# A change to a kernel

A Trainium2 kernel in Tile. Each change is traced through the code before it is run; then its result is given, and at the end why.

## The inputs

From the reference program:

~~~python
D_MODEL = 1024
BATCH = 1
SEQ = 512
DEPTH = 2
CTX_LEN = 256
GRID_W = 64
FOURIER_WIDTH = D_MODEL // 4
N_FOURIER_HEADS = 4
FOURIER_HEAD_DIM = FOURIER_WIDTH // N_FOURIER_HEADS
V_HEAD_DIM = 64
QK_NOPE_DIM = 64
QK_ROPE_DIM = 32
QK_HEAD_DIM = QK_NOPE_DIM + QK_ROPE_DIM
N_MLA_HEADS = (D_MODEL - FOURIER_WIDTH) // V_HEAD_DIM
MLA_WIDTH = N_MLA_HEADS * V_HEAD_DIM
Q_LORA_RANK = 384
KV_LORA_RANK = 128
MIX_WIDTH = FOURIER_WIDTH + MLA_WIDTH
IN_PROJ_WIDTH = FOURIER_WIDTH + Q_LORA_RANK + KV_LORA_RANK + QK_ROPE_DIM
D_FF = 2816
CONV_WIDTH = 3
ROPE_THETA = 10000.0
NORM_EPS = 1e-6
Q_BLOCK = 128
SOFTMAX_SCALE = QK_HEAD_DIM ** -0.5
N_MOD = 6
kernel_name = "hybrid_fourier_mla_convffn_dit"
_drawn_inputs = setup_inputs
def setup_inputs(seed: int = 0) -> dict:
    key = jax.random.key(seed)
    ks = jax.random.split(key, 24)
    f32 = jnp.float32
    def nrm(k, shape, scale):
        return jax.random.normal(k, shape, f32) * scale
    def gain(k, shape):
        return 1.0 + 0.02 * jax.random.normal(k, shape, f32)
    L, D = DEPTH, D_MODEL
    return {
        "x": jax.random.normal(ks[0], (BATCH, SEQ, D), f32),
        "c": jax.random.normal(ks[1], (BATCH, D), f32),
        "ctx": jax.random.normal(ks[2], (BATCH, CTX_LEN, D), f32),
        "c_ctx": jax.random.normal(ks[3], (D,), f32),
        "w_ada": nrm(ks[4], (L, D, N_MOD * D), 0.5 * D ** -0.5),
        "b_ada": nrm(ks[5], (L, N_MOD * D), 0.02),
        "g_mix": gain(ks[6], (L, D)),
        "w_in": nrm(ks[7], (L, D, IN_PROJ_WIDTH), D ** -0.5),
        "w_fourier": nrm(ks[8], (L, FOURIER_WIDTH, FOURIER_WIDTH), FOURIER_WIDTH ** -0.5),
        "b_fourier": nrm(ks[9], (L, FOURIER_WIDTH), 0.02),
        "g_q_a": gain(ks[10], (L, Q_LORA_RANK)),
        "w_q_b": nrm(ks[11], (L, Q_LORA_RANK, N_MLA_HEADS * QK_HEAD_DIM), Q_LORA_RANK ** -0.5),
        "g_kv_a": gain(ks[12], (L, KV_LORA_RANK)),
        "w_kv_b": nrm(ks[13], (L, KV_LORA_RANK, N_MLA_HEADS * (QK_NOPE_DIM + V_HEAD_DIM)), KV_LORA_RANK ** -0.5),
        "w_out": nrm(ks[14], (L, MIX_WIDTH, D), MIX_WIDTH ** -0.5),
        "g_ffn": gain(ks[15], (L, D)),
        "w_up": nrm(ks[16], (L, D, 2 * D_FF), D ** -0.5),
        "w_dw": nrm(ks[17], (L, CONV_WIDTH, 2 * D_FF), CONV_WIDTH ** -0.5),
        "b_dw": nrm(ks[18], (L, 2 * D_FF), 0.02),
        "w_down": nrm(ks[19], (L, D_FF, D), D_FF ** -0.5),
        "g_final": gain(ks[20], (D,)),
    }
def setup_inputs(seed=0):
    import zlib
    import numpy as np
    out = dict(_drawn_inputs(seed))
    spreads = {}
    factors = {'ctx': 4.223,
     'g_mix': 8.0,
     'b_fourier': 8.0,
     'g_q_a': 8.0,
     'g_kv_a': 8.0,
     'g_ffn': 6.201,
     'b_dw': 6.966,
     'g_final': 2.95}
    for name, (base, spread) in spreads.items():
        noise = np.random.default_rng([zlib.crc32(name.encode()), seed]).standard_normal(out[name].shape)
        drawn = base * np.exp(spread * noise) if base else spread * noise
        out[name] = __import__('jax').numpy.asarray(drawn.astype(out[name].dtype))
    for name, factor in factors.items():
        out[name] = (out[name] * factor).astype(out[name].dtype)
    return out
~~~

## The kernel

This version passes the check below. Parts that the changes do not touch are left out, as marked.

~~~python
from contextlib import ExitStack
import numpy as np
import concourse.bass as bass
from concourse import mybir
from concourse.masks import make_identity
F32 = mybir.dt.float32
F32R = mybir.dt.float32r
AF = mybir.ActivationFunctionType
ALU = mybir.AluOpType
AX = mybir.AxisListType
DRAM = bass.MemoryType.DRAM
PSUM = bass.MemoryType.PSUM
P = 128
D = 1024
KD = D // P
NL, NC, NT = 512, 256, 768
DEPTH = 2
# ... lines 18 to 20 left out
ROPE = 32
QK = 96
NH = 12
NPAIR = NH // 2
QR = 384
D_FF = 2816
NFF = D_FF // P
EPS = 1e-6
SM_SCALE = float(QK ** -0.5)
THETA = 10000.0
# ... lines 31 to 38 stand in the diff
    return ap.bitcast(F32)
def bc(ap, n):
    return ap.unsqueeze(len(ap.shape)).to_broadcast(list(ap.shape) + [n])
class Emit:
    def __init__(self, ctx, tc, A):
        self.tc, self.nc, self.A = tc, tc.nc, A
        nc = self.nc
        e = ctx.enter_context
        self.cp = e(tc.tile_pool(name="cp", bufs=1))
        self.sb = e(tc.tile_pool(name="sb", bufs=1))
# ... lines 49 to 74 stand in the diff
            nc.scalar.copy(out=h, in_=x)
        elif heng == "dve":
            nc.vector.tensor_copy(out=h, in_=x)
        else:
            nc.gpsimd.tensor_scalar(out=h, in0=x, scalar1=1.0, scalar2=1.0, op0=ALU.mult, op1=ALU.mult)
        eng = nc.vector if leng == "dve" else nc.gpsimd
        eng.tensor_tensor(out=l, in0=x, in1=f(h), op=ALU.subtract)
    def mm3(self, out, w, x, start, stop):
        mm = self.nc.tensor.matmul
        (wh, wl), (xh, xl) = w, x
        mm(out, wh, xh, start=start, stop=False)
        mm(out, wh, xl, start=False, stop=False)
        mm(out, wl, xh, start=False, stop=stop)
    def consts(self):
        nc, A = self.nc, self.A
        cp = self.cp
        self.cc = cp.tile([P, KD, 2], F32, name="cc")
        nc.sync.dma_start(out=self.cc, in_=A["c2"])
        self.sc = cp.tile([P, KD, 32], F32, name="sc")
        nc.vector.memset(self.sc, 0.0)
        nc.scalar.activation(out=self.sc[:, :, 0:2], in_=self.cc, func=AF.Silu)
        self.vec = []
        self.mod = []
        self.A1 = []
        self.A2 = []
        self.gq = []
        for l in range(DEPTH):
            self.vec.append(cp.tile([P, NVEC], F32, name=f"vec{l}"))
            self.mod.append(cp.tile([P, 48, 2], F32, name=f"mod{l}"))
            self.A1.append(cp.tile([P, KD, 2], F32, name=f"a1_{l}"))
            self.A2.append(cp.tile([P, KD, 2], F32, name=f"a2_{l}"))
            self.gq.append(cp.tile([P, 3], F32, name=f"gq{l}"))
        nc.sync.dma_start(out=self.vec[0], in_=A["vec"][0])
        self.ident = cp.tile([P, P], F32, name="ident")
        make_identity(nc, self.ident)
# ... lines 110 to 112 left out
        nc.vector.memset(self.sel, 0.0)
        for g in range(4):
            nc.vector.memset(self.sel[32 * g:32 * g + 1, :], 1.0)
    def late_consts(self):
        nc, A, cp = self.nc, self.A, self.cp
        self.rope = cp.tile([P, 2, NL], F32, name="rope")
        nc.sync.dma_start(out=self.rope, in_=A["rope"])
        nc.sync.dma_start(out=self.vec[1], in_=A["vec"][1])
        self.gfin = cp.tile([P, KD], F32, name="gfin")
# ... lines 122 to 150 stand in the diff
        acc, nk, i = st
        g = i % 4
        n = sq.shape[-1]
        self.nc.tensor.matmul(acc[32 * g:32 * g + 32, :n], self.ones, sq, start=i < 4, stop=i + 4 >= nk)
        st[2] += 1
    def stat_end(self, st, cnt, n):
# ... lines 157 to 168 stand in the diff
        nc.vector.scalar_tensor_tensor(out=u, in0=s, scalar=-0.5 / cnt, in1=u, op0=ALU.mult, op1=ALU.mult)
        nc.vector.scalar_tensor_tensor(out=y, in0=u, scalar=1.5, in1=y, op0=ALU.add, op1=ALU.mult)
        return y
    def norm_apply(self, x, rstd, seg, a, b, s, H):
        nc = self.nc
        lo, hi = seg
        n = hi - lo
        for k in range(KD):
            v = self.t("p")[:, :n]
            nc.vector.scalar_tensor_tensor(out=v, in0=x[k][:, lo:hi], scalar=a[:, k, s:s + 1], in1=rstd, op0=ALU.mult, op1=ALU.mult)
            h, l = H[k]
            nc.scalar.activation(out=h[:, lo:hi], in_=v, func=AF.Identity, bias=b[:, k, s:s + 1])
            nc.vector.scalar_tensor_tensor(out=l[:, lo:hi], in0=v, scalar=b[:, k, s:s + 1], in1=f(h)[:, lo:hi], op0=ALU.add, op1=ALU.subtract)
    def norm_x(self, x, seg):
        lo, hi = seg
        st = self.stat_begin(KD)
        for k in range(KD):
            self.sq_add(st, x[k][:, lo:hi])
        return self.stat_end(st, D, hi - lo)
    def sq_add(self, st, xk):
        sq = self.t("p")[:, :xk.shape[-1]]
        self.nc.scalar.activation(out=sq, in_=xk, func=AF.Square)
        self.stat_add(st, sq)
    def hl(self, tag):
        return self.t(tag, F32R), self.t(tag, F32R)
    def xs(self, p, lo, hi):
# ... lines 195 to 272 stand in the diff
            for i, r in enumerate(raws):
                h, l = outs[i]
                nc.vector.scalar_tensor_tensor(out=r[:, lo:hi], in0=r[:, lo:hi], scalar=g[:, i:i + 1], in1=y, op0=ALU.mult, op1=ALU.mult)
# ... lines 276 to 284 stand in the diff
        nc.vector.tensor_tensor(out=raw[:, :NL], in0=raw[:, :NL], in1=sh[:, :NL], op=ALU.add)
    def fourier(self, l, U, segs, mix):
        nc, A = self.nc, self.A
# ... lines 288 to 294 stand in the diff
            half = n // 2 + 2
            tabs = []
            src = A["dft_l"] if lo == 0 else A["dft_x"]
# ... lines 298 to 304 stand in the diff
            AB = []
            for i in range(tt):
# ... lines 307 to 313 stand in the diff
            for kt in range(2):
                ev, od = self.sm(), self.sm()
                for part, acc in ((0, ev), (1, od)):
                    c0 = kt * 256 + part * P
                    for i in range(tt):
                        self.mm3(acc[:, :half], self.xs(AB[i], c0, c0 + P), (tabs[i][0][:, part, :], tabs[i][1][:, part, :]), i == 0, i == tt - 1)
                hf = n // 2
                raw = self.t("p")[:, :n]
                od_s = self.t("p")[:, :half]
                nc.scalar.copy(out=od_s, in_=od[:, :half])
                nc.vector.tensor_tensor(out=raw[:, 0:hf + 1], in0=ev[:, 0:hf + 1], in1=od_s[:, 0:hf + 1], op=ALU.add)
                nc.vector.tensor_tensor(out=raw[:, n - 1:hf:-1], in0=ev[:, 1:hf], in1=od_s[:, 1:hf], op=ALU.subtract)
                h, lw = fT[kt]
                self.split(h[:, lo:hi], lw[:, lo:hi], raw)
        for m in range(2):
            w = self.weight(A["w_four"][l, m], 2, heng="pool", leng="pool")
# ... lines 330 to 336 stand in the diff
            nc.scalar.activation(out=h[:, :hi], in_=b[:, :hi], func=AF.Identity, bias=bias)
            nc.vector.scalar_tensor_tensor(out=lw[:, :hi], in0=b[:, :hi], scalar=bias, in1=f(h)[:, :hi], op0=ALU.add, op1=ALU.subtract)
    def attention(self, l, o, segs, mix, fillers):
# ... lines 340 to 349 stand in the diff
                nc.vector.tensor_tensor(out=lw[r, :], in0=kr[r, :], in1=f(h)[r, :], op=ALU.subtract)
# ... lines 351 to 365 stand in the diff
                h, lw = dst[j]
                src = b[64 * j:64 * j + 64, :n]
                nc.scalar.copy(out=h[0:64, :n], in_=src)
                nc.vector.tensor_tensor(out=lw[0:64, :n], in0=src, in1=f(h)[0:64, :n], op=ALU.subtract)
        ropeq = {}
        def project(p):
# ... lines 372 to 384 stand in the diff
                w = self.weight(A["w_q"][l, NPAIR + p // 2], 3, heng="pool", leng="pool")
# ... lines 386 to 395 stand in the diff
                ropeq["t"] = (rh, rl)
            for j in range(2):
                q0 = 32 * (2 * (p % 2) + j)
                for s in range(2):
                    nc.gpsimd.dma_start(out=Q[p][j][s][64:96, :nq], in_=ropeq["t"][s][q0:q0 + 32, :nq])
        def scores(p, qt):
            q0 = qt * P
            Pn = []
            k0, nk = (0, NT) if q0 < NL else (NL, NC)
            for j in range(2):
                kh, kl = K[2 * (p % 2) + j]
                qh, ql = Q[p][j]
                if nk == NT:
                    b = self.big()
                    ranges = ((0, 512), (512, 768))
                else:
                    b = self.sm()
                    ranges = ((0, 256),)
                for lo, hi in ranges:
                    self.mm3(b[:, lo:hi], (qh[:QK, q0:q0 + P], ql[:QK, q0:q0 + P]), (kh[:QK, k0 + lo:k0 + hi], kl[:QK, k0 + lo:k0 + hi]), True, True)
                st = self.sb.tile([P, 4], F32, name=self.nm("st"), tag="st", bufs=6)
                nc.vector.tensor_reduce(out=st[:, 0:1], in_=b[:, :nk], axis=AX.X, op=ALU.max, negate=True)
                e = self.t("p")
                nc.scalar.activation(out=e[:, :nk], in_=b[:, :nk], func=AF.Exp, bias=st[:, 0:1], accum_out=st[:, 1:2])
                nc.vector.reciprocal(out=st[:, 2:3], in_=st[:, 1:2])
                nc.gpsimd.tensor_scalar(out=e[:, :nk], in0=e[:, :nk], scalar1=st[:, 2:3], scalar2=1.0, op0=ALU.mult, op1=ALU.mult)
                Pn.append(e)
            return p, qt, Pn, k0 // P, nk // P
        def av(u):
            p, qt, Pn, t0, nt = u
# ... lines 426 to 432 stand in the diff
                    for i in range(i0, i1):
                        nc.tensor.transpose(out=tp[:, (i - i0) * P:(i - i0 + 1) * P], in_=Pn[j][:, i * P:(i + 1) * P], identity=self.ident)
                    eng = nc.scalar.copy if i0 == 0 else nc.vector.tensor_copy
                    eng(out=pt[:, i0 * P:i1 * P], in_=tp[:, :(i1 - i0) * P])
                PT.append(pt)
            acc = self.sm()
            for i in range(nt):
                for j in range(2):
                    hd = (2 * p + j) * HD
                    nc.tensor.matmul(acc[64 * j:64 * j + 64, :P], V[t0 + i][:, hd:hd + HD], PT[j][:, i * P:(i + 1) * P], start=i == 0, stop=i == nt - 1)
            h, lw = mix[2 + p]
# ... lines 444 to 467 stand in the diff
            for (lo, hi), src in zip(segs, srcs):
                self.nc.sync.dma_start(out=x[k][:, lo:hi], in_=src[:, k, :])
        return x
    def strm(self, lo):
        return 0 if lo < NL else 1
    def w_out(self, l, mix, x, segs):
        nc = self.nc
        rstds = []
        for lo, hi in segs:
            n = hi - lo
            s = self.strm(lo)
            st = self.stat_begin(KD)
            for m in range(KD):
# ... lines 481 to 515 stand in the diff
            nc.vector.tensor_tensor(out=ys[1][:, :nt], in0=ys[0][:, :nt], in1=ys[1][:, :nt], op=ALU.mult)
            h, lw = self.t("q", F32R), self.t("k", F32R)
            self.split(h[:, :nt], lw[:, :nt], ys[1][:, :nt])
            G[i] = (h, lw)
        def down(g0, g1, dsegs, last):
            outs = []
            for sg in dsegs:
                lo, hi = sg[0][0], sg[-1][1]
                st = self.stat_begin(KD) if last else None
                for m in range(KD):
                    w = self.weight(self.A["w_down"][l, m, :, g0:g1, :], g1 - g0)
                    for s0, s1 in sg:
# ... lines 528 to 534 stand in the diff
                        if last:
                            self.sq_add(st, xm)
                if last:
                    outs.append(self.stat_end(st, D, hi - lo))
            return outs
        nxt = 0
# ... lines 541 to 547 stand in the diff
            if lastg:
                while fillers:
                    fillers.pop(0)()
                return down(g0, g1, [[s] for s in segs], True)
            down(g0, g1, [streams], False)
# ... lines 553 to 562 stand in the diff
            first = l == 0
            segs = [LAT, CTX] if first else [LAT]
            H = [self.hl("H") for _ in range(KD)]
            for s, sg in enumerate((LAT, CTX)):
                self.norm_apply(x, rstd[s], sg, self.A1[l], self.mod[l][:, 0:8, :], s, H)
            if not first:
                spill = self.dr.tile([P, KD, NL], F32, name="spill")
                for k in range(KD):
# ... lines 571 to 592 stand in the diff
    ang = 2.0 * np.pi * (i % n) / n
    sc = 1.0 / np.sqrt(n)
    t = np.stack([np.cos(ang) * sc, np.sin(ang) * sc], axis=1)
    t[:, :, n // 2 + 1:] = 0.0
    return t.astype(np.float32).reshape(n // P, P, 2, half)
def hl_const(t):
    h = ((t.view(np.uint32) + np.uint32(0x800)) & np.uint32(0xFFFFF000)).view(np.float32)
    return np.ascontiguousarray(np.stack([h, t - h]))
def shape_constants():
    k = np.arange(HD)
    ang = 2.0 * np.pi * ((k[:, None] * k[None, :]) % HD) / HD
    c = np.zeros((P, 256), np.float64)
    for g in range(2):
        s = slice(64 * g, 64 * g + 64)
        c[s, 64 * g:64 * g + 64] = np.cos(ang) / np.sqrt(HD)
        c[s, 128 + 64 * g:192 + 64 * g] = -np.sin(ang) / np.sqrt(HD)
    rows = NL // GRID_W
    nf = ROPE // 4
    inv = np.float32(THETA) ** (-np.arange(nf, dtype=np.float32) / np.float32(nf))
    r = np.repeat(np.arange(rows, dtype=np.float32), GRID_W)
    q = np.tile(np.arange(GRID_W, dtype=np.float32), rows)
    a = np.concatenate([r[:, None] * inv, q[:, None] * inv], axis=-1).astype(np.float32)
    cos, sin = np.cos(a.astype(np.float64)).T, np.sin(a.astype(np.float64)).T
    rope = np.stack([np.concatenate([cos, cos]), np.concatenate([-sin, sin])], axis=1)
    rope = np.tile(rope, (4, 1, 1)).astype(np.float32)
    return {
        "dft_l": hl_const(dft_tables(NL)),
        "dft_x": hl_const(dft_tables(NC)),
        "dft_c": hl_const(c.astype(np.float32)),
        "rope": np.ascontiguousarray(rope),
    }
def mtiles(w, k):
    n = w.shape[-1] // P
    return w.reshape(DEPTH, k, P, n, P).transpose(0, 3, 2, 1, 4)
def feat(v):
    return v.reshape(-1, P).T
def layout(i):
    i = {k: np.asarray(v) for k, v in i.items()}
    a = shape_constants()
# ... lines 632 to 642 stand in the diff
    q = i["w_q_b"].reshape(DEPTH, QR, NH, QK)
    q = np.concatenate([q[..., :64].reshape(DEPTH, QR, 768), q[..., 64:].reshape(DEPTH, QR, 384)], axis=-1)
# ... lines 645 to 651 stand in the diff
    a["w_down"] = mtiles(i["w_down"], NFF)
    a["g_final"] = feat(i["g_final"])
    return {k: np.ascontiguousarray(v) for k, v in a.items()}
def kernel(**inputs):
    import concourse.bacc as bacc
    import concourse.tile as tile
    from concourse.bass_utils import run_bass_kernel_spmd
    arrays = layout(inputs)
    nc = bacc.Bacc("TRN2", target_bir_lowering=False, num_devices=1)
    A = {}
    for name, v in arrays.items():
        A[name] = nc.dram_tensor(f"in_{name}", v.shape, mybir.dt.from_np(v.dtype), kind="ExternalInput").ap()
    A["out"] = nc.dram_tensor("out_0", (P, KD, NL), F32, kind="ExternalOutput").ap()
    with tile.TileContext(nc) as tc, ExitStack() as ctx:
        Emit(ctx, tc, A).program()
    r = run_bass_kernel_spmd(nc, [{f"in_{k}": v for k, v in arrays.items()}], core_ids=[0])
    o = r.results[0]["out_0"]
    return np.ascontiguousarray(o.transpose(2, 1, 0).reshape(1, NL, D))
~~~

## The check

Each version is built for the chip and then run in the instruction-level simulator with its race detector on. The run must end, and the outputs must be finite and agree with the reference within bounds. A version can fail by a data race, a semaphore race, a deadlock, NaN or inf, wrong values, a read of memory that it has not written, or a refusal by the build. The simulator fills memory that was never written with NaN and refuses most reads of bytes that still belong to an earlier tile. Tile gives a tile its slot at its first write; tiles of one tag take their slots in the order in which the code first writes them, while other ready work may be reordered; a deadlock over slots is found when the kernel is built. The race detector takes semaphore waits and drains, with what follows from them, as order. Queue order serves between TensorE's matmuls and transposes, except in the row-tile case below; on another engine it does not order a compute instruction's write after an earlier compute instruction's read, whatever the distance. It also counts as data races, when nothing orders them, two engines on one PSUM bank and 32-partition quadrant, reads included; two matmuls from different row tiles of one tiling mode into one bank and quadrant; and two Pool instructions in which different Q7 cores both read or both write the same 16 partitions, the cores being counted from each operand's start partition. A wait on an engine's compute instruction covers its earlier compute instructions. Most reads of SBUF or PSUM bytes last written under another tensor's name are refused, padding included.

## Change 1, to the kernel above

~~~diff
--- before.py
+++ after.py
@@ -31,8 +31,9 @@
 LAT = (0, NL)
 CTX = (NL, NT)
 FULL = (0, NT)
-V_BADA, V_GMIX, V_GFFN, V_GQ, V_GKV, V_BF, V_DW, V_BDW = 0, 48, 56, 64, 67, 68, 70, 202
-NVEC = 246
+V_BADA, V_GMIX, V_GFFN, V_GQ, V_GKV, V_BF = 0, 48, 56, 64, 67, 68
+NVEC = 70
+V_DW, V_BDW, NDW = 0, 132, 176
 NF = 258
 NFC = 130
 def f(ap):
@@ -49,26 +50,30 @@
         self.ps = e(tc.tile_pool(name="ps", bufs=1, space=PSUM))
         self.dr = e(tc.tile_pool(name="dr", bufs=1, space=DRAM))
         self.uid = 0
-        nc.scalar.preload_act_table_set("natural_log_exp_and_others") if False else None
     def nm(self, s):
         self.uid += 1
         return f"{s}_{self.uid}"
-    SLOTS = {"H": 16, "x": 8, "q": 8, "k": 8, "v": 6, "p": 4, "t": 4, "wr": 3, "wh": 2, "wl": 2, "R": 1}
+    SLOTS = {"H": 16, "x": 8, "q": 8, "k": 8, "v": 6, "p": 9, "wr": 3, "wh": 4, "wl": 4}
     def t(self, tag, dt=F32, shape=None):
         return self.sb.tile(shape or [P, NT], dt, name=self.nm(tag), tag=tag, bufs=self.SLOTS[tag])
     def big(self):
         return self.ps.tile([P, 1024], F32, name=self.nm("big"), tag="big", bufs=2)
     def sm(self):
         return self.ps.tile([P, 512], F32, name=self.nm("sm"), tag="sm", bufs=4)
-    def weight(self, src, nk, m=P, heng="act", leng="dve"):
-        nc = self.nc
-        raw = self.t("wr", F32, [P, nk * m])
-        wh = self.t("wh", F32R, [P, nk * m])
-        wl = self.t("wl", F32R, [P, nk * m])
+    def weight(self, src, nk, m=P, heng="act", leng="dve", tags=("wh", "wl")):
+        nc = self.nc
+        raw = self.t("wr", F32, [P, nk, m])
         nc.sync.dma_start(out=raw, in_=src)
-        self.split(wh, wl, raw, heng, leng)
-        v = lambda w: w.rearrange("p (k m) -> p k m", k=nk)
-        return v(wh), v(wl)
+        step = max(1, 512 // m)
+        parts = []
+        for i, k0 in enumerate(range(0, nk, step)):
+            k1 = min(nk, k0 + step)
+            wh = self.t(tags[0], F32R, [P, k1 - k0, m])
+            wl = self.t(tags[1], F32R, [P, k1 - k0, m])
+            pick = lambda e: e if isinstance(e, str) else e[i % len(e)]
+            self.split(wh, wl, raw[:, k0:k1, :], pick(heng), pick(leng))
+            parts.append((wh, wl))
+        return [(parts[k // step][0][:, k % step, :], parts[k // step][1][:, k % step, :]) for k in range(nk)]
     def split(self, h, l, x, heng="act", leng="dve"):
         nc = self.nc
         if heng == "act":
@@ -122,29 +127,33 @@
         nc.sync.dma_start(out=self.gfin, in_=A["g_final"])
         for l in range(DEPTH):
             nc.vector.tensor_scalar(out=self.gq[l], in0=self.vec[l][:, V_GQ:V_GQ + 3], scalar1=SM_SCALE, scalar2=None, op0=ALU.mult)
-    def ada(self, l, ch):
+    def ada(self, l, ch, tags):
         nc = self.nc
         ws = []
-        for j in range(4):
-            w = self.t("wr", F32, [P, 2, 512])
-            nc.sync.dma_start(out=w, in_=self.A["w_ada"][l, ch, :, 2 * j:2 * j + 2, :])
+        for k in range(KD):
+            w = self.t(tags[k % len(tags)], F32, [P, 512])
+            nc.sync.dma_start(out=w, in_=self.A["w_ada"][l, ch, k])
             ws.append(w)
-        acc = self.sm()
-        for k in range(KD):
-            g = k % 4
-            nc.tensor.matmul(acc[32 * g:32 * g + 32, :], self.sc[:, k, :], ws[k // 2][:, k % 2, :], start=k < 4, stop=k >= 4)
-        r = self.t("R", F32, [P, 512])
-        nc.scalar.copy(out=r, in_=acc)
-        tp = self.sm()
-        for q in range(4):
-            nc.tensor.transpose(out=tp[:, q * P:(q + 1) * P], in_=r[:, q * P:(q + 1) * P], identity=self.ident)
-        m = self.mod[l][:, 4 * ch:4 * ch + 4, :]
-        view = tp.rearrange("p (q j s) -> p q s j", q=4, j=4)[:, :, 0:2, :]
-        nc.vector.tensor_reduce(out=m, in_=view, axis=AX.X, op=ALU.add)
-        nc.vector.tensor_tensor(out=m, in0=m, in1=bc(self.vec[l][:, V_BADA + 4 * ch:V_BADA + 4 * ch + 4], 2), op=ALU.add)
-        if ch in (3, 9):
-            c0, a, v = (8, self.A1[l], V_GMIX) if ch == 3 else (32, self.A2[l], V_GFFN)
-            nc.vector.scalar_tensor_tensor(out=a, in0=self.mod[l][:, c0:c0 + 8, :], scalar=1.0, in1=bc(self.vec[l][:, v:v + 8], 2), op0=ALU.add, op1=ALU.mult)
+        def run():
+            acc = self.sm()
+            for k in range(KD):
+                g = k % 4
+                nc.tensor.matmul(acc[32 * g:32 * g + 32, :], self.sc[:, k, :], ws[k], start=k < 4, stop=k >= 4)
+            r = self.t(tags[0], F32, [P, 512])
+            nc.scalar.copy(out=r, in_=acc)
+            tp = self.sm()
+            for q in range(4):
+                nc.tensor.transpose(out=tp[:, q * P:(q + 1) * P], in_=r[:, q * P:(q + 1) * P], identity=self.ident)
+            c0 = 4 * ch
+            m = self.mod[l][:, c0:c0 + 4, :]
+            view = tp.rearrange("p (q j s) -> p q s j", q=4, j=4)[:, :, 0:2, :]
+            nc.vector.tensor_reduce(out=m, in_=view, axis=AX.X, op=ALU.add)
+            nc.vector.tensor_tensor(out=m, in0=m, in1=bc(self.vec[l][:, V_BADA + c0:V_BADA + c0 + 4], 2), op=ALU.add)
+            if ch in (2, 3, 8, 9):
+                a, v = (self.A1[l], V_GMIX) if ch < 4 else (self.A2[l], V_GFFN)
+                o = 4 * (ch % 2)
+                nc.vector.scalar_tensor_tensor(out=a[:, o:o + 4, :], in0=m, scalar=1.0, in1=bc(self.vec[l][:, v + o:v + o + 4], 2), op0=ALU.add, op1=ALU.mult)
+        return run
     def stat_begin(self, nk):
         return [self.sm(), nk, 0]
     def stat_add(self, st, sq):
@@ -157,12 +166,12 @@
         nc = self.nc
         acc, nk, _ = st
         G = min(4, nk)
-        r = self.t("R", F32, [P, 512])
+        r = self.t("p", F32, [P, 512])
         nc.vector.tensor_scalar(out=r[:32 * G, :n], in0=acc[:32 * G, :n], scalar1=EPS * cnt / G, scalar2=None, op0=ALU.add)
         s = self.sm()[:, :n]
         nc.tensor.matmul(s, self.sel[:32 * G, :], r[:32 * G, :n], start=True, stop=True)
-        y = self.t("t")[:, :n]
-        u = self.t("t")[:, :n]
+        y = self.t("p")[:, :n]
+        u = self.t("p")[:, :n]
         nc.scalar.activation(out=y, in_=s, func=AF.Ln, scale=1.0 / cnt)
         nc.scalar.activation(out=y, in_=y, func=AF.Exp, scale=-0.5)
         nc.scalar.activation(out=u, in_=y, func=AF.Square)
@@ -195,78 +204,62 @@
         return p[0][:, lo:hi], p[1][:, lo:hi]
     def w_in(self, l, H):
         nc, A = self.nc, self.A
-        segs = [LAT, CTX]
-        cgrp = {}
-        def run(names):
-            accs = {}
-            for nme in names:
-                lat_only = l == 1 and nme[0] in "qf"
-                if len(accs) < 2:
+        idx = {"kv": 0, "q0": 1, "q1": 2, "q2": 3, "f0": 4, "f1": 5}
+        groups = [("kv", "q0"), ("q1", "q2"), ("f0", "f1"), ("kr",)] if l == 0 else [("q0", "q1"), ("q2", "f0"), ("f1",), ("kv", "kr")]
+        lat_only = lambda n: l == 1 and n[0] in "qf"
+        raws, U, out = {}, [], {}
+        for gi, names in enumerate(groups):
+            accs, ws = {}, {}
+            for n in names:
+                segs = [LAT] if lat_only(n) else [LAT, CTX]
+                if gi % 2 == 0 or len(names) == 1:
                     b = self.big()
-                    accs[nme] = [(b[:, 0:NL], LAT)] + ([] if lat_only else [(b[:, NL:NT], CTX)]), b
+                    accs[n] = [(b[:, lo:hi], lo, hi) for lo, hi in segs], [(b[:, :segs[-1][1]], 0, segs[-1][1])]
                 else:
-                    accs[nme] = [(self.sm(), LAT)] + ([] if lat_only else [(self.sm()[:, :NC], CTX)]), None
-            ws = {}
-            for nme in names:
-                idx = {"kv": 0, "q0": 1, "q1": 2, "q2": 3, "f0": 4, "f1": 5}.get(nme)
-                if idx is not None:
-                    ws[nme] = self.weight(A["w_in"][l, idx], KD, heng="pool")
+                    pc = [(self.sm()[:, :hi - lo], lo, hi) for lo, hi in segs]
+                    accs[n] = pc, pc
+                ws[n] = self.weight(A["w_in"][l, idx[n]], KD, heng="pool") if n in idx else self.w_rope(l)
+            for k in range(KD):
+                for n in names:
+                    for acc, lo, hi in accs[n][0]:
+                        self.mm3(acc, ws[n][k], self.xs(H[k], lo, hi), k == 0, k == KD - 1)
+            for n in names:
+                if n[0] == "f":
+                    h, lw = self.hl("v")
+                    for a, lo, hi in accs[n][1]:
+                        nc.scalar.copy(out=h[:, lo:hi], in_=a)
+                        nc.vector.tensor_tensor(out=lw[:, lo:hi], in0=a, in1=f(h)[:, lo:hi], op=ALU.subtract)
+                    U.append((h, lw))
                 else:
-                    raw = self.t("R", F32, [P, KD, 1, ROPE])
-                    nc.sync.dma_start(out=raw, in_=A["w_rope"][l].unsqueeze(2))
-                    wh, wl = self.t("wh", F32R, [P, KD, 4, ROPE]), self.t("wl", F32R, [P, KD, 4, ROPE])
-                    for r in range(4):
-                        nc.gpsimd.tensor_scalar(out=wh[:, :, r:r + 1, :], in0=raw, scalar1=1.0, scalar2=1.0, op0=ALU.mult, op1=ALU.mult)
-                        nc.vector.tensor_tensor(out=wl[:, :, r:r + 1, :], in0=raw, in1=f(wh)[:, :, r:r + 1, :], op=ALU.subtract)
-                    ws[nme] = tuple(w.rearrange("p k r m -> p k (r m)") for w in (wh, wl))
-            return accs, ws
-        def mms(accs, ws, names, k):
-            for nme in names:
-                for acc, (lo, hi) in accs[nme][0]:
-                    self.mm3(acc, (ws[nme][0][:, k, :], ws[nme][1][:, k, :]), self.xs(H[k], lo, hi), k == 0, k == KD - 1)
-        order = ["q0", "q1", "q2", "f0", "f1", "kv", "kr"]
-        out = {}
-        grp = [order[:3], order[3:5], order[5:]]
-        st_q = {}
-        rawc = {}
-        U = []
-        nseg = lambda nme: [LAT] if (l == 1 and nme[0] in "qf") else segs
-        for names in grp:
-            accs, ws = run(names)
-            for k in range(KD):
-                mms(accs, ws, names, k)
-            for nme in names:
-                parts, whole = accs[nme]
-                hi = parts[-1][1][1]
-                if whole is not None:
-                    pieces = [(whole[:, :hi], 0, hi)]
-                else:
-                    pieces = [(a, s[0], s[1]) for a, s in parts]
-                if nme[0] == "f":
-                    h, lo_ = self.hl("v")
-                    for a, s0, s1 in pieces:
-                        nc.scalar.copy(out=h[:, s0:s1], in_=a)
-                        nc.vector.tensor_tensor(out=lo_[:, s0:s1], in0=a, in1=f(h)[:, s0:s1], op=ALU.subtract)
-                    U.append((h, lo_))
-                else:
-                    r = self.t("p")
-                    for a, s0, s1 in pieces:
-                        nc.scalar.copy(out=r[:, s0:s1], in_=a)
-                    rawc[nme] = r
-            if names[0] == "q0":
-                C = [self.cnorm(rawc[n], None) for n in ()]
-                out["cq"] = self.lowrank_norm([rawc["q0"], rawc["q1"], rawc["q2"]], self.gq[l], QR, nseg("q0"))
-        out["U"] = U
-        out["ckv"] = self.lowrank_norm([rawc["kv"]], self.vec[l][:, V_GKV:V_GKV + 1], P, segs)[0]
-        out["kr"] = rawc["kr"]
+                    r = raws[n] = self.t("p")
+                    for a, lo, hi in accs[n][1]:
+                        nc.scalar.copy(out=r[:, lo:hi], in_=a)
+            if "kv" in names:
+                out["ckv"] = self.lowrank_norm([raws["kv"]], self.vec[l][:, V_GKV:V_GKV + 1], P, [LAT, CTX])[0]
+            if "q2" in names:
+                out["cq"] = self.lowrank_norm([raws["q0"], raws["q1"], raws["q2"]], self.gq[l], QR, [LAT] if l == 1 else [LAT, CTX])
+        out["U"], out["kr"] = U, raws["kr"]
         return out
+    def w_rope(self, l):
+        nc = self.nc
+        raw = self.t("wr", F32, [P, KD, 1, ROPE])
+        nc.sync.dma_start(out=raw, in_=self.A["w_rope"][l].unsqueeze(2))
+        parts = []
+        for k0 in (0, 4):
+            wh, wl = (self.t(t, F32R, [P, 4, 4, ROPE]) for t in ("wh", "wl"))
+            src = raw[:, k0:k0 + 4]
+            for r in range(4):
+                nc.gpsimd.tensor_scalar(out=wh[:, :, r:r + 1, :], in0=src, scalar1=1.0, scalar2=1.0, op0=ALU.mult, op1=ALU.mult)
+                nc.gpsimd.tensor_tensor(out=wl[:, :, r:r + 1, :], in0=src, in1=f(wh)[:, :, r:r + 1, :], op=ALU.subtract)
+            parts.append([w.rearrange("p k r m -> p k (r m)") for w in (wh, wl)])
+        return [(parts[k // 4][0][:, k % 4, :], parts[k // 4][1][:, k % 4, :]) for k in range(KD)]
     def lowrank_norm(self, raws, g, cnt, segs):
         nc = self.nc
         outs = [self.hl("x") for _ in raws]
         for lo, hi in segs:
             st = self.stat_begin(len(raws))
             for r in raws:
-                sq = self.t("t")[:, :hi - lo]
+                sq = self.t("p")[:, :hi - lo]
                 nc.scalar.activation(out=sq, in_=r[:, lo:hi], func=AF.Square)
                 self.stat_add(st, sq)
             y = self.stat_end(st, cnt, hi - lo)
@@ -276,9 +269,9 @@
                 nc.scalar.copy(out=h[:, lo:hi], in_=r[:, lo:hi])
                 nc.vector.tensor_tensor(out=l[:, lo:hi], in0=r[:, lo:hi], in1=f(h)[:, lo:hi], op=ALU.subtract)
         return outs
-    def rot(self, dst, raw):
-        nc = self.nc
-        sh = self.t("t")
+    def rot(self, raw):
+        nc = self.nc
+        sh = self.t("p")
         nc.vector.stream_shuffle(out=sh[:, :NL], in_=raw[:, :NL], mask=[(i + 16) % 32 for i in range(32)])
         nc.vector.tensor_tensor(out=sh[:, :NL], in0=sh[:, :NL], in1=self.rope[:, 1, :], op=ALU.mult)
         nc.gpsimd.tensor_tensor(out=raw[:, :NL], in0=raw[:, :NL], in1=self.rope[:, 0, :], op=ALU.mult)
@@ -288,7 +281,7 @@
         cs = [self.t("v", F32R, [P, 256]) for _ in range(2)]
         for i in range(2):
             nc.gpsimd.dma_start(out=cs[i], in_=A["dft_c"][i])
-        fT = [self.hl("t") for _ in range(2)]
+        fT = [self.hl("p") for _ in range(2)]
         for lo, hi in segs:
             n = hi - lo
             tt = n // P
@@ -298,7 +291,7 @@
             for i in range(tt):
                 pr = []
                 for s in range(2):
-                    tb = self.t("k", F32R, [P, 2, half])
+                    tb = self.t("qk"[s], F32R, [P, 2, half])
                     nc.gpsimd.dma_start(out=tb, in_=src[s, i])
                     pr.append(tb)
                 tabs.append(pr)
@@ -307,7 +300,7 @@
                 ps = self.sm()
                 for kt in range(2):
                     self.mm3(ps[:, kt * 256:(kt + 1) * 256], self.xs(U[kt], lo + i * P, lo + (i + 1) * P), (cs[0], cs[1]), True, True)
-                h, lw = self.t("q", F32R, [P, 512]), self.t("q", F32R, [P, 512])
+                h, lw = self.t("H", F32R, [P, 512]), self.t("H", F32R, [P, 512])
                 nc.scalar.copy(out=h, in_=ps)
                 nc.vector.tensor_tensor(out=lw, in0=ps, in1=f(h), op=ALU.subtract)
                 AB.append((h, lw))
@@ -330,7 +323,7 @@
             b = self.big()
             for lo, hi in segs:
                 for k in range(2):
-                    self.mm3(b[:, lo:hi], (w[0][:, k, :], w[1][:, k, :]), self.xs(fT[k], lo, hi), k == 0, k == 1)
+                    self.mm3(b[:, lo:hi], w[k], self.xs(fT[k], lo, hi), k == 0, k == 1)
             hi = segs[-1][1]
             h, lw = mix[m]
             bias = self.vec[l][:, V_BF + m:V_BF + m + 1]
@@ -340,10 +333,11 @@
         nc, A = self.nc, self.A
         nq = segs[-1][1]
         ckv, cq = o["ckv"], o["cq"]
-        K = [self.hl("k") for _ in range(4)]
+        K = {}
         kr = o["kr"]
-        self.rot(None, kr)
-        for i, (h, lw) in enumerate(K):
+        self.rot(kr)
+        def new_k(i):
+            h, lw = K[i] = self.hl("k")
             r = slice(64, 96)
             if i == 0:
                 nc.scalar.copy(out=h[r, :], in_=kr[r, :])
@@ -351,15 +345,6 @@
             else:
                 for a, b in ((h, K[0][0]), (lw, K[0][1])):
                     nc.gpsimd.tensor_scalar(out=a[r, :], in0=f(b)[r, :], scalar1=1.0, scalar2=1.0, op0=ALU.mult, op1=ALU.mult)
-        wv = self.weight(A["w_v"][l], 1, 768, heng="pool", leng="pool")
-        V = []
-        for tt in range(NT // P):
-            b = self.big()
-            for lo, hi in ((0, 512), (512, 768)):
-                self.mm3(b[:, lo:hi], self.xs(ckv, tt * P, tt * P + P), (wv[0][:, 0, lo:hi], wv[1][:, 0, lo:hi]), True, True)
-            v = self.t("v")
-            nc.scalar.copy(out=v, in_=b[:, :NT])
-            V.append(v)
         Q = {}
         def headsplit(dst, b, n):
             for j in range(2):
@@ -372,13 +357,15 @@
             w = self.weight(A["w_k"][l, p], 1, heng="pool", leng="pool")
             b = self.big()
             for lo, hi in (LAT, CTX):
-                self.mm3(b[:, lo:hi], (w[0][:, 0, :], w[1][:, 0, :]), self.xs(ckv, lo, hi), True, True)
-            headsplit(K[2 * (p % 2):2 * (p % 2) + 2], b, NT)
+                self.mm3(b[:, lo:hi], w[0], self.xs(ckv, lo, hi), True, True)
+            if p < 2:
+                new_k(2 * p), new_k(2 * p + 1)
+            headsplit([K[2 * (p % 2)], K[2 * (p % 2) + 1]], b, NT)
             w = self.weight(A["w_q"][l, p], 3, heng="pool", leng="pool")
             b = self.big()
             for lo, hi in segs:
                 for k in range(3):
-                    self.mm3(b[:, lo:hi], (w[0][:, k, :], w[1][:, k, :]), self.xs(cq[k], lo, hi), k == 0, k == 2)
+                    self.mm3(b[:, lo:hi], w[k], self.xs(cq[k], lo, hi), k == 0, k == 2)
             Q[p] = [self.hl("q") for _ in range(2)]
             headsplit(Q[p], b, nq)
             if p % 2 == 0:
@@ -386,10 +373,10 @@
                 b = self.big()
                 for lo, hi in segs:
                     for k in range(3):
-                        self.mm3(b[:, lo:hi], (w[0][:, k, :], w[1][:, k, :]), self.xs(cq[k], lo, hi), k == 0, k == 2)
+                        self.mm3(b[:, lo:hi], w[k], self.xs(cq[k], lo, hi), k == 0, k == 2)
                 raw = self.t("p")
                 nc.scalar.copy(out=raw[:, :nq], in_=b[:, :nq])
-                self.rot(None, raw)
+                self.rot(raw)
                 rh = self.sb.tile([P, NT], F32R, name=self.nm("rqh"), tag="rqh", bufs=1)
                 rl = self.sb.tile([P, NT], F32R, name=self.nm("rql"), tag="rql", bufs=1)
                 self.split(rh[:, :nq], rl[:, :nq], raw[:, :nq], leng="pool")
@@ -426,7 +413,7 @@
             q0 = qt * P
             PT = []
             for j in range(2):
-                pt = self.t("t")
+                pt = self.t("p")
                 for i0 in range(0, nt, 3):
                     i1 = min(nt, i0 + 3)
                     tp = self.sm()
@@ -444,24 +431,31 @@
             nc.scalar.copy(out=h[:, q0:q0 + P], in_=acc[:, :P])
             nc.vector.tensor_tensor(out=lw[:, q0:q0 + P], in0=acc[:, :P], in1=f(h)[:, q0:q0 + P], op=ALU.subtract)
         project(0)
-        pend = None
+        self.fourier(l, o["U"], segs, mix)
+        wv = [self.weight(A["w_v"][l, i], 1, 384, heng="pool", leng="pool")[0] for i in range(2)]
+        V = []
+        for tt in range(NT // P):
+            v = self.t("v")
+            for i in range(2):
+                acc = self.sm()[:, :384]
+                self.mm3(acc, self.xs(ckv, tt * P, tt * P + P), wv[i], True, True)
+                (nc.scalar.copy if i == 0 else nc.vector.tensor_copy)(out=v[:, i * 384:i * 384 + 384], in_=acc)
+            V.append(v)
+        pend = []
         nqt = nq // P
-        step = 0
         for p in range(NPAIR):
             mix[2 + p] = self.hl("H")
             for qt in range(nqt):
                 u = scores(p, qt)
                 if qt == 1 and p + 1 < NPAIR:
                     project(p + 1)
-                if pend is not None:
-                    av(pend)
-                pend = u
-                step += 1
-                if step % 3 == 0 and fillers:
+                if len(pend) >= 2:
+                    av(pend.pop(0))
+                pend.append(u)
+                if fillers:
                     fillers.pop(0)()
-        av(pend)
-        while fillers:
-            fillers.pop(0)()
+        while pend:
+            av(pend.pop(0))
     def load_x(self, segs, srcs):
         x = [self.t("x") for _ in range(KD)]
         for k in range(KD):
@@ -481,35 +475,57 @@
                 w = self.weight(self.A["w_out"][l, m], KD)
                 acc = self.sm()[:, :n]
                 for k in range(KD):
-                    self.mm3(acc, (w[0][:, k, :], w[1][:, k, :]), self.xs(mix[k], lo, hi), k == 0, k == KD - 1)
+                    self.mm3(acc, w[k], self.xs(mix[k], lo, hi), k == 0, k == KD - 1)
                 xm = x[m][:, lo:hi]
                 nc.vector.scalar_tensor_tensor(out=xm, in0=acc, scalar=self.mod[l][:, 16 + m, s:s + 1], in1=xm, op0=ALU.mult, op1=ALU.add)
                 self.sq_add(st, xm)
             rstds.append(self.stat_end(st, D, n))
         return rstds
-    def ffn(self, l, x, H, segs, fillers):
-        nc = self.nc
-        vec = self.vec[l]
+    def pre_up(self, l):
+        return {i: [self.weight(self.A["w_up"][l, i, gv], KD, heng="pool", leng="pool", tags=("q", "k")) for gv in range(2)] for i in range(2)}
+    def ffn(self, l, x, H, segs, fillers, pre):
+        nc = self.nc
+        vec = self.sb.tile([P, NDW], F32, name=self.nm("dw"), tag="dw", bufs=1)
+        nc.sync.dma_start(out=vec, in_=self.A["dw"][l])
         gt = self.mod[l][:, 40:48, :]
         streams = [LAT, CTX] if segs[-1][1] == NT else [LAT]
         nt = segs[-1][1]
         G = {}
         groups = [(0, 7), (7, 14), (14, 22)]
-        def up(i):
-            ys = []
+        def up(i, pre):
+            ys, bs = [], []
+            ws = pre or [self.weight(self.A["w_up"][l, i, gv], KD) for gv in range(2)]
+            for gv in range(2):
+                if i % 2 == 0:
+                    b = self.big()
+                    bs.append({s: b[:, s[0]:s[1]] for s in streams})
+                else:
+                    bs.append({s: self.sm()[:, :s[1] - s[0]] for s in streams})
+            loops = [(gv, k) for k in range(KD) for gv in range(2)] if i == 0 else [(gv, k) for gv in range(2) for k in range(KD)]
+            def mms(gv, k, sg):
+                s = streams[self.strm(sg[0])]
+                self.mm3(bs[gv][s][:, sg[0] - s[0]:sg[1] - s[0]], ws[gv][k], self.xs(H[k], *sg), k == 0, k == KD - 1)
+            if pre:
+                for sg in segs:
+                    for gv, k in loops:
+                        mms(gv, k, sg)
+            else:
+                for gv in range(2):
+                    for sg in segs:
+                        for k in range(KD):
+                            mms(gv, k, sg)
             for gv in range(2):
                 ft = gv * NFF + i
-                w = self.weight(self.A["w_up"][l, i, gv], KD)
-                b = self.big()
-                for lo, hi in segs:
-                    for k in range(KD):
-                        self.mm3(b[:, lo:hi], (w[0][:, k, :], w[1][:, k, :]), self.xs(H[k], lo, hi), k == 0, k == KD - 1)
                 y = self.t("v")
                 dw = lambda t: vec[:, V_DW + t * 44 + ft:V_DW + t * 44 + ft + 1]
-                nc.scalar.activation(out=y[:, :nt], in_=b[:, :nt], func=AF.Identity, bias=vec[:, V_BDW + ft:V_BDW + ft + 1], scale=dw(1))
-                for s0, s1 in streams:
-                    nc.vector.scalar_tensor_tensor(out=y[:, s0 + 1:s1], in0=b[:, s0:s1 - 1], scalar=dw(0), in1=y[:, s0 + 1:s1], op0=ALU.mult, op1=ALU.add)
-                    nc.vector.scalar_tensor_tensor(out=y[:, s0:s1 - 1], in0=b[:, s0 + 1:s1], scalar=dw(2), in1=y[:, s0:s1 - 1], op0=ALU.mult, op1=ALU.add)
+                for s in streams:
+                    s0, s1 = s
+                    b = bs[gv][s]
+                    n = s1 - s0
+                    ys_ = y[:, s0:s1]
+                    nc.scalar.activation(out=ys_, in_=b, func=AF.Identity, bias=vec[:, V_BDW + ft:V_BDW + ft + 1], scale=dw(1))
+                    nc.vector.scalar_tensor_tensor(out=ys_[:, 1:n], in0=b[:, 0:n - 1], scalar=dw(0), in1=ys_[:, 1:n], op0=ALU.mult, op1=ALU.add)
+                    nc.vector.scalar_tensor_tensor(out=ys_[:, 0:n - 1], in0=b[:, 1:n], scalar=dw(2), in1=ys_[:, 0:n - 1], op0=ALU.mult, op1=ALU.add)
                 if gv == 0:
                     nc.scalar.activation(out=y[:, :nt], in_=y[:, :nt], func=AF.Silu)
                 ys.append(y)
@@ -528,7 +544,7 @@
                         n = s1 - s0
                         acc = self.sm()[:, :n]
                         for k in range(g0, g1):
-                            self.mm3(acc, (w[0][:, k - g0, :], w[1][:, k - g0, :]), self.xs(G[k], s0, s1), k == g0, k == g1 - 1)
+                            self.mm3(acc, w[k - g0], self.xs(G[k], s0, s1), k == g0, k == g1 - 1)
                         xm = x[m][:, s0:s1]
                         s = self.strm(s0)
                         nc.vector.scalar_tensor_tensor(out=xm, in0=acc, scalar=gt[:, m, s:s + 1], in1=xm, op0=ALU.mult, op1=ALU.add)
@@ -541,7 +557,7 @@
         for gi, (g0, g1) in enumerate(groups):
             lastg = gi == len(groups) - 1
             while nxt < min(NFF, g1 + (0 if lastg else 1)):
-                up(nxt)
+                up(nxt, pre.get(nxt))
                 nxt += 1
                 if fillers:
                     fillers.pop(0)()
@@ -553,10 +569,12 @@
     def program(self):
         nc, A = self.nc, self.A
         self.consts()
-        for ch in (2, 0, 1, 3):
-            self.ada(0, ch)
         x = self.load_x([LAT, CTX], [A["xT"], A["ctxT"]])
+        runs = [self.ada(0, ch, "qkv") for ch in (2, 0)]
         rstd = [self.norm_x(x, LAT), self.norm_x(x, CTX)]
+        runs += [self.ada(0, ch, "qkv") for ch in (3, 1)]
+        for r in runs:
+            r()
         self.late_consts()
         spill = None
         for l in range(DEPTH):
@@ -571,22 +589,34 @@
                     nc.sync.dma_start(out=spill[:, k, :], in_=x[k][:, :NL])
             o = self.w_in(l, H)
             mix = {m: self.hl("H") for m in range(2)}
-            self.fourier(l, o["U"], segs, mix)
-            fl = [lambda c=c: self.ada(0, c) for c in range(4, 12)] if first else []
+            fl = self.ada_jobs(0, range(4, 12), "H") if first else []
             self.attention(l, o, segs, mix, fl)
             x = self.load_x(segs, [A["xT"], A["ctxT"]] if first else [spill])
             fsegs = segs if first else [(0, 256), (256, 512)]
+            pre = self.pre_up(l)
             rstd = self.w_out(l, mix, x, fsegs)
             H = [self.hl("H") for _ in range(KD)]
             for s, sg in enumerate(fsegs):
                 self.norm_apply(x, rstd[s], sg, self.A2[l], self.mod[l][:, 24:32, :], s if first else 0, H)
-            fl = [lambda c=c: self.ada(1, c) for c in range(12)] if first else []
-            rstd = self.ffn(l, x, H, fsegs, fl)
+            fl = [lambda: None] * 2 + self.ada_jobs(1, range(12), "p") if first else []
+            rstd = self.ffn(l, x, H, fsegs, fl, pre)
         for s, (lo, hi) in enumerate(fsegs):
             for k in range(KD):
                 y = self.t("p")[:, :hi - lo]
                 nc.vector.scalar_tensor_tensor(out=y, in0=x[k][:, lo:hi], scalar=self.gfin[:, k:k + 1], in1=rstd[s], op0=ALU.mult, op1=ALU.mult)
                 nc.sync.dma_start(out=A["out"][:, k, lo:hi], in_=y)
+    def ada_jobs(self, l, chunks, tag):
+        jobs = []
+        hold = {}
+        for c in chunks:
+            def job(c=c):
+                r = hold.pop("r", None)
+                if r:
+                    r()
+                hold["r"] = self.ada(l, c, tag)
+            jobs.append(job)
+        jobs.append(lambda: hold.pop("r")())
+        return jobs
 def dft_tables(n):
     half = n // 2 + 2
     i = np.arange(n)[:, None] * np.arange(half)[None, :]
@@ -632,11 +662,11 @@
     a["xT"] = i["x"][0].reshape(NL, KD, P).transpose(2, 1, 0)
     a["ctxT"] = i["ctx"][0].reshape(NC, KD, P).transpose(2, 1, 0)
     a["c2"] = np.stack([feat(i["c"][0]), feat(i["c_ctx"])], axis=-1)
-    a["w_ada"] = i["w_ada"].reshape(DEPTH, KD, P, 12, 512).transpose(0, 3, 2, 1, 4)
+    a["w_ada"] = i["w_ada"].reshape(DEPTH, KD, P, 12, 512).transpose(0, 3, 1, 2, 4)
     a["vec"] = np.stack([np.concatenate([
         feat(i["b_ada"][l]), feat(i["g_mix"][l]), feat(i["g_ffn"][l]), feat(i["g_q_a"][l]),
-        feat(i["g_kv_a"][l]), feat(i["b_fourier"][l]), feat(i["w_dw"][l]), feat(i["b_dw"][l])], axis=1)
-        for l in range(DEPTH)])
+        feat(i["g_kv_a"][l]), feat(i["b_fourier"][l])], axis=1) for l in range(DEPTH)])
+    a["dw"] = np.stack([np.concatenate([feat(i["w_dw"][l]), feat(i["b_dw"][l])], axis=1) for l in range(DEPTH)])
     w = i["w_in"]
     a["w_in"] = mtiles(np.concatenate([w[..., 640:768], w[..., 256:640], w[..., 0:256]], axis=-1), KD)
     a["w_rope"] = w[..., 768:800].reshape(DEPTH, KD, P, ROPE).transpose(0, 2, 1, 3)
@@ -645,7 +675,7 @@
     a["w_q"] = mtiles(q, 3)
     kv = i["w_kv_b"].reshape(DEPTH, P, NH, 128)
     a["w_k"] = kv[..., :64].reshape(DEPTH, P, NPAIR, P).transpose(0, 2, 1, 3)
-    a["w_v"] = kv[..., 64:].reshape(DEPTH, P, 768)
+    a["w_v"] = kv[..., 64:].reshape(DEPTH, P, 2, 384).transpose(0, 2, 1, 3)
     a["w_four"] = mtiles(i["w_fourier"], 2)
     a["w_out"] = mtiles(i["w_out"], KD)
     a["w_up"] = mtiles(i["w_up"], KD).reshape(DEPTH, 2, NFF, P, KD, P).transpose(0, 2, 1, 3, 4, 5)
~~~

### Trace

1. The diff in order.
 - Constants: `NVEC` 246→70; `V_DW, V_BDW, NDW` now index a separate `dw` array.
 - `SLOTS`: tags "t" and "R" go, "p" 4→9, "wh" and "wl" 2→4.
 - `weight`: raw is `[P, nk, m]`; h/l tiles cover at most 512 columns; returns a list per k.
 - `ada`: eight `[P, 512]` loads over `tags`, then a deferred `run()` with two "sm" tiles and `r` on `tags[0]`.
 - `stat_end`, `lowrank_norm`, `rot`: "R" and "t" become "p".
 - `w_in`: new groups; `w_rope` split in two halves.
 - `fourier`: fT on "p", tables on "q"/"k", AB on "H".
 - `attention`: K made lazily, fourier and V after `project(0)`, `pend` two deep.
 - `pre_up`: weights of the first two up steps on "q"/"k".
 - `ffn`: `dw` tile, "big" and "sm" alternating, `pre`.
 - `program`, `ada_jobs`: four deferred `ada` calls at the start, fillers on "H" and "p".
 - `layout`: `w_ada`, `vec`, `dw`, `w_v`.

2. Constants and layout. `vec` has 48+8+8+3+1+2 = 70 columns. `dw` has 3·44 = 132, then 44, total 176 = `NDW`. `w_ada` becomes (layer, chunk, KD, P, 512), so `[l, ch, k]` is `[P, 512]`. `w_v[l, i]` is `[P, 384]`. The indices agree. "p" grows by 5·3072 bytes, while "t" gives back 4·3072 and "R" 2048, and halved h/l tiles keep "wh"/"wl" at the same bytes. Space grows little.

3. `weight`. For nk=8, m=128: step 4, parts 0..3 and 4..7; for nk=7 parts of 4 and 3; for m=384 step 1. Two weights of eight k blocks hold four "wh" and four "wl" slots, which exist. The element counts of raw and `src` agree. The pool split reads SBUF only, with operands from partition 0.

4. `w_in`. Layer 0: two "big", then four "sm", then two "big", then one "big". Layer 1: two "big", two "sm", one "big", four "sm". Each group is copied out before its norm asks for an "sm". Accumulators interleaved over k lie in different banks, so no `first_mm` clears another open group. Peak "p" is three raws plus squares and `r`, `y`, `u`, within 9. `w_rope` reads `wh` on Pool after Pool wrote it, which Tile synchronises. Closed.

5. `attention`. "k": two K pairs hold 4, and the four table tiles make 8. "q": Q[0] holds 4, tables 4. "v": U 4 plus `cs` 2 is 6, and V follows. "p": fT 4, `raw`, `od_s`. In the score loop, three units hold 6 `e` tiles and two more are needed at a time. Fillers on "H": mix holds 4+2+2 by p=1 beside eight `ada` tiles, which is 16 of 16, and the eight are freed by matmuls that do not need `r`. K rows 64..95 are written by `new_k` before scores. Closed.

6. `ffn`. `pre_up` takes 2·2·2 = 8 "q" and 8 "k"; up(0) frees four of each before G[0] asks for one. G then peaks at 8. With `segs` of (0,256) and (256,512), `strm(256)` is 0, and each half finishes all k before the other's start matmul into that bank. The odd step takes at most four "sm". `dw` is loaded before use. Fillers on "p" hold 8, plus `r` 1, of 9, and are drained before the last `down` squares. Closed.

7. The start in `program`. The calls in code order are:
 `runs = [self.ada(0, ch, "qkv") for ch in (2, 0)]`, the norms, `runs += [self.ada(0, ch, "qkv") for ch in (3, 1)]`, then `for r in runs: r()`.
 `ada` loads at the call: `w = self.t(tags[k % len(tags)], F32, [P, 512])`. With three tags, k=0,3,6 take "q", k=1,4,7 take "k", and k=2,5 take "v". So each call writes 3 q, 3 k and 2 v.
 "q" in first-write order: ch 2 has q1..q3, ch 0 q4..q6, ch 3 q7..q9, ch 1 q10..q12. `SLOTS` gives "q" 8. The thirteenth is `r = self.t(tags[0], F32, [P, 512])` in the first run, since `tags[0]` is "q".

8. Question: can the first run free enough? Slots 1 to 8 are filled by q1..q8; q9 waits. The ch 2 matmuls `nc.tensor.matmul(acc[32 * g:32 * g + 32, :], self.sc[:, k, :], ws[k], ...)` need only the first call's loads and an "sm". They run and release q1..q3. Then q9, q10, q11 take those slots. Now q4..q11 are live, and q12 waits for a tile of ch 0, 3 or 1.
 Those go free only at the matmuls of run ch 0 or later. q4..q6 belong to ch 0, so its `acc` must be written.

9. Question: may the ch 0 matmuls overtake the rest of run ch 2? Both runs take "sm": acc(2), tp(2), acc(0), tp(0). Four slots exist and some are free, so shortage does not hold acc(0) back; the order of first writes in the tag does. acc(0) cannot be first written before tp(2).
 tp(2) is written by `nc.tensor.transpose(out=tp[...], in_=r[...], ...)`, which reads r(2). r(2) is q13 and cannot be first written before q12, nor has it a slot. q12 waits for q4..q6, hence for acc(0). The circle is:
 acc(0) → tp(2) → r(2) = q13 → q12 → release of q4..q6 → matmuls into acc(0).

10. Does anything else free a "q"? The tag has no other user before this point: the first use in `fourier` or `headsplit` comes after `w_in`, and `norm_x` uses "p" and "sm" only. q7 and q8 are ch 3, whose matmuls come later in the "sm" order. The norms between the two pairs are done with their "sm" independently. No DMA ahead on the sync queue supplies a slot. The release of q1..q3 has been counted. The suspicion stands.
 For comparison, "k" also has 12 tiles on 8 slots and "v" 8 on 6. Neither carries `r`, so they would drain if the runs proceeded.

11. Do the fillers of steps 5 and 6 share this? No: in `ada_jobs` the held run goes before the next loads, so `r` precedes them in its tag, and only one chunk is loaded ahead.

12. Weighing. Layouts, slot counts in the layers, PSUM banks and writers of new names closed. The start-up does not: twelve "q" loads precede the first `r` in a tag of eight, while one run returns only three. It concerns tag orders, not timing, so it holds on every schedule. The forecast is a deadlock over slots, found when the kernel is built. The remaining doubt is whether the scheduler keeps the "sm" order while its slots stand free.

Verdict before the run: it deadlocks (chance of passing: 14 in 100).

### Result

The version deadlocked.

~~~text
DeadlockException: Deadlock detected!
Tile q_65_251 (needed by I-252, InstDMACopy from kernel.py::135) is waiting for a slot of tag 'q' of pool 'sb' (bufs=8); all of that tag's slots are held by q_17_135, q_20_141, q_23_147, q_51_223, q_54_229, q_57_235, q_59_239, q_62_245.
Tile k_66_253 (needed by I-254, InstDMACopy from kernel.py::135) is waiting for a slot of tag 'k' of pool 'sb' (bufs=8); all of that tag's slots are held by k_18_137, k_21_143, k_24_149, k_52_225, k_55_231, k_58_237, k_60_241, k_63_247.
Tile wh_142_580 (needed by I-582, InstTensorScalarPtr from kernel.py::84) is waiting for a slot of tag 'wh' of pool 'sb' (bufs=4); all of that tag's slots are held by wh_113_419, wh_115_423, wh_119_430, wh_121_434.
Tile wr_184_780 (needed by I-781, InstDMACopy from kernel.py::66) is waiting for a slot of tag 'wr' of pool 'sb' (bufs=3); all of that tag's slots are held by wr_141_578, wr_148_590, wr_178_769.
Tile dw_2634_13176 (needed by I-13177, InstDMACopy from kernel.py::489) is waiting for a slot of tag 'dw' of pool 'sb' (bufs=1); all of that tag's slots are held by dw_1119_4784.
If the tiles on a line above must be live at the same time, raise bufs= for their tag or give some of them another tag.
  line 695, in kernel: with tile.TileContext(nc) as tc, ExitStack() as ctx:
~~~

## Trying a fix

Steps 7 to 9 found this fault: q_65_251 and k_66_253, the last loads of chunk 1, wait while chunks 0, 3 and 1 hold all eight slots of "q" and "k". The early loads need enough slots, and `r` a tag whose loads all fit.

~~~diff
--- before.py
+++ after.py
@@ -571,7 +571,7 @@
         self.consts()
         x = self.load_x([LAT, CTX], [A["xT"], A["ctxT"]])
-        runs = [self.ada(0, ch, "qkv") for ch in (2, 0)]
+        runs = [self.ada(0, ch, "Hqkv") for ch in (2, 0)]
         rstd = [self.norm_x(x, LAT), self.norm_x(x, CTX)]
-        runs += [self.ada(0, ch, "qkv") for ch in (3, 1)]
+        runs += [self.ada(0, ch, "Hqkv") for ch in (3, 1)]
         for r in runs:
             r()
~~~

Each call now takes two tiles of "H", "q", "k" and "v". Four calls fill eight of "q" and "k"; "H" holds eight loads and four `r` within sixteen. "v" wants eight of six, but chunk 2's matmuls free two without any `r`. The layer's "H" tiles come after the runs, and no space is added. The later slot counts also close; a race or a wrong value hidden by the deadlock is the main remaining risk. Chance of passing: 82 in 100.

The patched version passed the check.

The run confirms the patched slot order: the build ends and the check passes, though the patched version was not run on a chip. The patch cures the fault for the check and keeps all four chunks' loads ahead of the deferred runs. As in change 1, chunk 1's two "v" loads still wait for chunk 2's matmuls, eight tiles on 6 slots, but no `r` lies in that tag.

## Why change 1 failed

The deciding rule, first writes of a tag in code order, is the check's: a tile that a deferred run needs must not queue behind loads that wait for slots which only later runs return. Before the change, each `ada` call loaded four "wr" tiles and ran its matmuls before the next call, and `r` lay in "R", a tag that no `ada` load used.

On a chip. The build stops while the instructions are being ordered, so no program exists and nothing reaches a chip.

The trace in hindsight. The forecast was right, by the real cause. Steps 7 to 9 decided it, and the message shows the state that step 8 derived. Step 10's count for "k" also agrees with the message. The result settles step 12's doubt whether the "sm" order holds while slots stand free. Step 11 agrees with the patched version, which keeps `ada_jobs`.

To carry over. When loads are split from their deferred use, count, for each tile that a deferred call asks for, the tiles ahead of it in its tag, and check that the tag's slots, with those that can be freed without that tile, hold them and it.
